# A change to a kernel

A Trainium2 kernel in Tile. Each change is traced through the code before it is run; then its result is given, and at the end why.

## The inputs

From the reference program:

~~~python
D_MODEL = 2048
BATCH = 1
SEQ = 512
DEPTH = 1
ATTN_HEADS = 8
QK_NOPE_DIM = 128
QK_ROPE_DIM = 64
QK_HEAD_DIM = QK_NOPE_DIM + QK_ROPE_DIM
V_HEAD_DIM = 128
Q_LORA_RANK = 512
KV_LORA_RANK = 512
ATTN_WIDTH = ATTN_HEADS * V_HEAD_DIM
ROPE_THETA = 10000.0
Q_BLOCK = 128
LRU_WIDTH = D_MODEL - ATTN_WIDTH
LRU_BLOCKS = 8
LRU_BLOCK_DIM = LRU_WIDTH // LRU_BLOCKS
LRU_C = 8.0
CONV_WIDTH = 4
CONV_LEFT = 2
N_DIRS = 2
D_FF = 4 * D_MODEL
LN_EPS = 1e-5
RMS_EPS = 1e-6
DEEPNORM_ALPHA = (2.0 * DEPTH) ** 0.25
DEEPNORM_BETA = (8.0 * DEPTH) ** -0.25
IN_WIDTH = Q_LORA_RANK + KV_LORA_RANK + QK_ROPE_DIM + 2 * LRU_WIDTH
SPLIT_POINTS = (
    Q_LORA_RANK,
    Q_LORA_RANK + KV_LORA_RANK,
    Q_LORA_RANK + KV_LORA_RANK + QK_ROPE_DIM,
    Q_LORA_RANK + KV_LORA_RANK + QK_ROPE_DIM + LRU_WIDTH,
)
kernel_name = 'bidir_hybrid_mla_rglru_deepnorm'
_first_inputs = setup_inputs
_narrow_inputs = setup_inputs
~~~

The reference program's inputs, by name, type and shape:

~~~text
x: float32 [1, 512, 2048]
positions: int32 [1, 512]
ln_in_g: float32 [2048]
ln_in_b: float32 [2048]
w_in: float32 [1, 2048, 3136]
q_norm_g: float32 [1, 512]
kv_norm_g: float32 [1, 512]
w_uq: float32 [1, 512, 1536]
w_ukv: float32 [1, 512, 2048]
conv_w: float32 [1, 4, 1024]
conv_b: float32 [1, 1024]
rg_w_a: float32 [1, 2, 8, 128, 128]
rg_b_a: float32 [1, 2, 8, 128]
rg_w_i: float32 [1, 2, 8, 128, 128]
rg_b_i: float32 [1, 2, 8, 128]
rg_lambda: float32 [1, 2, 1024]
w_out: float32 [1, 2048, 2048]
ln1_g: float32 [1, 2048]
ln1_b: float32 [1, 2048]
w_up: float32 [1, 2048, 8192]
w_down: float32 [1, 8192, 2048]
ln2_g: float32 [1, 2048]
ln2_b: float32 [1, 2048]
~~~

## The kernel

This version passes the check below.

~~~python
import math
import numpy as np
import concourse.bass as bass
import concourse.tile as tile
from concourse import mybir
from concourse.masks import make_identity
F32 = mybir.dt.float32
F32R = mybir.dt.float32r
I32 = mybir.dt.int32
AF = mybir.ActivationFunctionType
ALU = mybir.AluOpType
AX = mybir.AxisListType.X
PSUM = bass.MemoryType.PSUM
DRAM = bass.MemoryType.DRAM
P = 128
S = 512
D = 2048
KT = D // P
DFF = 8192
NH = 8
LRU = 1024
ALPHA = 2.0 ** 0.25
SCALE = 192.0 ** -0.5
LN_EPS = 1e-5
RMS_EPS = 1e-6
_VECS = [("ln_in_g", 16), ("ln_in_b", 16), ("q_norm_g", 4), ("kv_norm_g", 4), ("conv_w", 32),
         ("conv_b", 8), ("rg_b_a", 16), ("rg_b_i", 16), ("rg_lambda", 16), ("ln1_g", 16),
         ("ln1_b", 16), ("ln2_g", 16), ("ln2_b", 16)]
_COL = {}
_n = 0
for _name, _w in _VECS:
    _COL[_name] = _n
    _n += _w
NVEC = _n
NCONST = 4
PO1, PO2 = 100, 100
XL0, CKV0, KPE0, CQ0, GL0 = 0, 8, 12, 13, 17
def body(tc, x, pos, vecs, consts, w_in, w_uq, w_kn, w_v, w_rg, w_out, w_up, w_down, out):
    nc = tc.nc
    V, A, T, G = nc.vector, nc.scalar, nc.tensor, nc.gpsimd
    class pool:
        def __init__(self, name, side="left", bufs=1, space=None):
            kw = dict(space=space) if space is not None else dict(side=side)
            self.cm = tc.tile_pool(name=name, bufs=bufs, **kw)
            self.p = self.cm.__enter__()
            self.tile = self.p.tile
        def free(self):
            self.cm.__exit__(None, None, None)
    def free(p):
        p.free()
    dram = pool("dram", space=DRAM)
    ps = pool("ps", space=PSUM)
    cp = pool("const")
    wr = pool("wring")
    h_dram = dram.tile([KT, P, S], F32, name="h_dram")
    h1_dram = dram.tile([KT, P, S], F32, name="h1_dram")
    u_dram = [dram.tile([P, 8, 8, S // 2], F32, name=f"u_dram{c}") for c in range(4)]
    vec = cp.tile([P, NVEC], F32, name="vec")
    nc.sync.dma_start(out=vec, in_=vecs)
    con = cp.tile([P, NCONST], F32, name="con")
    nc.sync.dma_start(out=con, in_=consts)
    ident = cp.tile([P, P], F32, name="ident")
    make_identity(nc, ident)
    ones = cp.tile([P, P], F32, name="ones")
    V.memset(ones, 1.0)
    mhalf = cp.tile([P, 4], F32, name="mhalf")
    V.memset(mhalf, -0.5)
    def col(name, k):
        c = _COL[name] + k
        return vec[:, c:c + 1]
    def slab(src, w=1024, dst=None):
        with tc.high_priority(offset=PO1):
            return slab_(src, w, dst)
    def slab_(src, w, dst):
        raw = wr.tile([P, 1024], F32, tag="raw", name="raw", bufs=3)
        nc.sync.dma_start(out=raw[:, :w], in_=src)
        if dst is None:
            hi = wr.tile([P, 1024], F32R, tag="whi", name="whi", bufs=3)
            lo = wr.tile([P, 1024], F32R, tag="wlo", name="wlo", bufs=2)
        else:
            hi, lo = dst
        A.activation(hi[:, :w], raw[:, :w], AF.Copy)
        V.tensor_tensor(out=lo[:, :w], in0=raw[:, :w], in1=hi[:, :w].bitcast(F32), op=ALU.subtract)
        return hi, lo
    def mm3(acc, wh, wl, xh, xl, first, last):
        T.matmul(acc, wh, xh, start=first, stop=False)
        T.matmul(acc, wh, xl, start=False, stop=False)
        T.matmul(acc, wl, xh, start=False, stop=last)
    def linear(slabs, xh, xl, kts, loaded=None):
        acc = ps.tile([P, S], F32, tag="mm", name="mm", bufs=3)
        n = len(kts)
        per = 8
        for s0 in range(0, n, per):
            m = min(per, n - s0)
            wh, wl = loaded[s0 // per] if loaded else slab(slabs[kts[s0] // per], m * P)
            for j in range(m):
                kt = kts[s0 + j]
                mm3(acc, wh[:, j * P:(j + 1) * P], wl[:, j * P:(j + 1) * P], xh[kt], xl[kt],
                    s0 + j == 0, s0 + j == n - 1)
        return acc
    def split(f, hi, lo):
        A.activation(hi, f, AF.Copy)
        V.tensor_tensor(out=lo, in0=f, in1=hi.bitcast(F32), op=ALU.subtract)
    def stats_add(f, stats, j):
        tr = ps.tile([P, 4, P], F32, tag="tr", name="tr", bufs=3)
        for t in range(4):
            T.transpose(out=tr[:, t, :], in_=f[:, t * P:(t + 1) * P], identity=ident)
        for t in range(4):
            V.bn_stats(out=stats[:, t, j, :], in_=tr[:, t, :])
    def to_tokens(f, stats, j):
        tr = ps.tile([P, 4, P], F32, tag="tr", name="tr", bufs=3)
        for t in range(4):
            T.transpose(out=tr[:, t, :], in_=f[:, t * P:(t + 1) * P], identity=ident)
        for t in range(4):
            V.bn_stats(out=stats[:, t, j, :], in_=tr[:, t, :])
        A.activation(f, tr.rearrange("p a b -> p (a b)"), AF.Copy)
    def normalise(R, stats, sp, then):
        mv = aggr(stats, KT, sp)
        rs = rsqrt_cols(mv[:, :, 1], LN_EPS, sp)
        nb = sp.tile([P, 4], F32, name="nb")
        V.scalar_tensor_tensor(out=nb, in0=mv[:, :, 0], scalar=-1.0, in1=rs, op0=ALU.mult, op1=ALU.mult)
        for g in range(0, KT, 4):
            for t in range(4):
                v = R[:, g:g + 4, t, :]
                if t % 2 or g > 0:
                    V.tensor_scalar(out=v, in0=v, scalar1=mv[:, t, 0:1], scalar2=rs[:, t:t + 1],
                                    op0=ALU.subtract, op1=ALU.mult)
                else:
                    A.activation(v, v, AF.Identity, scale=rs[:, t:t + 1], bias=nb[:, t:t + 1])
            for k in range(g, g + 4):
                then(k)
    def affine(k, f, gname, bname):
        tf = to_features(f)
        if k % 2:
            A.activation(f, tf, AF.Identity, scale=col(gname, k), bias=col(bname, k))
        else:
            V.tensor_scalar(out=f, in0=tf, scalar1=col(gname, k), scalar2=col(bname, k),
                            op0=ALU.mult, op1=ALU.add)
    def to_features(f):
        tr = ps.tile([P, 4, P], F32, tag="tr", name="trb", bufs=3)
        for t in range(4):
            T.transpose(out=tr[:, t, :], in_=f[:, t * P:(t + 1) * P], identity=ident)
        return tr.rearrange("p a b -> p (a b)")
    def rsqrt_cols(var, eps, sp):
        ve = sp.tile([P, 4], F32, name="ve")
        V.tensor_scalar(out=ve, in0=var, scalar1=eps, scalar2=None, op0=ALU.add)
        rs = sp.tile([P, 4], F32, name="rs")
        G.tensor_tensor(out=rs, in0=ve, in1=mhalf, op=ALU.pow)
        return rs
    def bcast(c4, sp):
        bc = ps.tile([P, S], F32, tag="tr", name="bc", bufs=3)
        for t in range(4):
            dg = sp.tile([P, P], F32, tag="dg", name="dg", bufs=2)
            V.tensor_scalar(out=dg, in0=ident, scalar1=c4[:, t:t + 1], scalar2=None, op0=ALU.mult)
            T.matmul(bc[:, t * P:(t + 1) * P], ones, dg, start=True, stop=True)
        return bc
    def aggr(stats, n, sp):
        mv = sp.tile([P, 4, 2], F32, name="mv")
        for t in range(4):
            V.bn_aggr(out=mv[:, t, :], in_=stats[:, t, :n, :])
        return mv
    cn_p = pool("cn")
    lat = {n: cn_p.tile([P, 4, S], F32R, name=n) for n in ("cqh", "cql", "ckh", "ckl")}
    cqh, cql, ckh, ckl = ([lat[n][:, k] for k in range(4)] for n in ("cqh", "cql", "ckh", "ckl"))
    ctab = cn_p.tile([P, S], F32, name="ctab")
    stab = cn_p.tile([P, S], F32, name="stab")
    KA = cn_p.tile([P, S], F32R, name="KA")
    KB = cn_p.tile([P, S], F32R, name="KB")
    yl_p = pool("yl", "right")
    ylru = [yl_p.tile([P, S], F32, name=f"ylru{k}") for k in range(8)]
    h_p = pool("h", "right")
    hh = [h_p.tile([P, S], F32R, name=f"hh{k}") for k in range(KT)]
    hl = [h_p.tile([P, S], F32R, name=f"hl{k}") for k in range(KT)]
    ORDER = "x0 k0 k1 x1 k2 k3 x2 p0 q0 x3 q1 q2 x4 q3 g0 x5 g1 g2 x6 g3 x7 g4 g5 g6 g7".split()
    BASE = {"x": XL0, "k": CKV0, "p": KPE0, "q": CQ0, "g": GL0}
    order_n = [BASE[w[0]] + int(w[1]) for w in ORDER]
    HS = S // 2
    st_p = pool("start", "right")
    xt = [st_p.tile([P, D], F32, name=f"x{t}") for t in range(4)]
    def x_load(t):
        for c in range(2):
            nc.sync.dma_start(out=xt[t][:, c * 1024:(c + 1) * 1024],
                              in_=x[t * P:(t + 1) * P, c * 1024:(c + 1) * 1024])
    NG = 3
    spare = [tuple(lat[n][:, 2 * g:2 * g + 2].rearrange("p a b -> p (a b)") for n in nn)
             for nn in (("cqh", "cql"), ("ckh", "ckl")) for g in range(2)]
    sl = {}
    def g_slab(n, hf):
        m = order_n[n]
        sl[n, hf] = slab_(w_in[2 * m + hf], 1024, None if hf == 0 and n < 2 else spare.pop(0))
    x_load(0)
    x_load(1)
    for n in range(NG):
        g_slab(n, 0)
    x_load(2)
    for n in range(NG):
        g_slab(n, 1)
    x_load(3)
    for th in range(2):
        for t in (2 * th, 2 * th + 1):
            st = st_p.tile([P, 4, 6], F32, name="st", bufs=2)
            for c in range(4):
                V.bn_stats(out=st[:, c, :], in_=xt[t][:, c * S:(c + 1) * S])
            mv = st_p.tile([P, 2], F32, name="mvx", bufs=2)
            V.bn_aggr(out=mv, in_=st)
            ve = st_p.tile([P, 1], F32, name="vex", bufs=2)
            V.tensor_scalar(out=ve, in0=mv[:, 1:2], scalar1=LN_EPS, scalar2=None, op0=ALU.add)
            rs = st_p.tile([P, 1], F32, name="rsx", bufs=2)
            G.tensor_tensor(out=rs, in0=ve, in1=mhalf[:, 0:1], op=ALU.pow)
            for c in range(2):
                v = xt[t][:, c * 1024:(c + 1) * 1024]
                V.tensor_scalar(out=v, in0=v, scalar1=mv[:, 0:1], scalar2=rs,
                                op0=ALU.subtract, op1=ALU.mult)
        hs = slice(th * HS, (th + 1) * HS)
        for k in range(KT):
            tr = ps.tile([P, 2, P], F32, tag="tr", name="trx", bufs=3)
            for t in range(2):
                T.transpose(out=tr[:, t, :], in_=xt[2 * th + t][:, k * P:(k + 1) * P], identity=ident)
            hf = st_p.tile([P, HS], F32, name="hf", bufs=16)
            A.activation(hf, tr.rearrange("p a b -> p (a b)"), AF.Identity,
                         scale=col("ln_in_g", k), bias=col("ln_in_b", k))
            split(hf, hh[k][:, hs], hl[k][:, hs])
            nc.sync.dma_start(out=h_dram[k][:, hs], in_=hf)
    zpre = {}
    zacc = [ps.tile([P, S], F32, tag="mm", name="mm", bufs=3) for _ in range(NG)]
    for th in range(2):
        hs = slice(th * HS, (th + 1) * HS)
        for hf in range(2):
            for j in range(8):
                k = 8 * hf + j
                ws = slice(j * P, (j + 1) * P)
                for n in range(NG):
                    wh, wl = sl[n, hf]
                    o = zacc[n][:, hs]
                    T.matmul(o, wh[:, ws], hh[k][:, hs], start=th == 0 and k == 0, stop=False)
                    T.matmul(o, wh[:, ws], hl[k][:, hs], start=False, stop=False)
                    T.matmul(o, wl[:, ws], hh[k][:, hs], start=False, stop=th == 1 and k == KT - 1)
    for n in range(NG):
        zpre[order_n[n]] = zacc[n]
    free(st_p)
    wk = pool("work", "right")
    posi = wk.tile([P, S], I32, tag="gelu", name="posi", bufs=2)
    nc.sync.dma_start(out=posi, in_=pos)
    ang = wk.tile([P, S], F32, tag="a2", name="ang", bufs=2)
    V.tensor_copy(out=ang, in_=posi)
    V.tensor_scalar(out=ang, in0=ang, scalar1=con[:, 0:1], scalar2=None, op0=ALU.mult)
    nrd = wk.tile([P, S], F32, tag="hb", name="nrd", bufs=2)
    MAGIC = 12582912.0
    V.tensor_scalar(out=nrd, in0=ang, scalar1=1.0 / (2 * math.pi), scalar2=MAGIC,
                    op0=ALU.mult, op1=ALU.add)
    V.tensor_scalar(out=nrd, in0=nrd, scalar1=-MAGIC, scalar2=None, op0=ALU.add)
    c1, c2 = 6.25, 0.033203125
    c3 = 2 * math.pi - c1 - c2
    for c in (c1, c2, c3):
        V.scalar_tensor_tensor(out=ang, in0=nrd, scalar=-c, in1=ang, op0=ALU.mult, op1=ALU.add)
    V.tensor_scalar(out=ang, in0=ang, scalar1=3.1415925, scalar2=-3.1415925,
                    op0=ALU.min, op1=ALU.max)
    A.activation(nrd, ang, AF.Abs)
    A.activation(stab, ang, AF.Sin)
    A.activation(ctab, nrd, AF.Sin, scale=-1.0, bias=con[:, 2:3])
    V.tensor_scalar(out=stab, in0=stab, scalar1=con[:, 1:2], scalar2=None, op0=ALU.mult)
    def rotary(acc, o, wp):
        z = wp.tile([P, S], F32, tag="rz", name="rz")
        A.activation(z, acc, AF.Copy)
        zs = wp.tile([P, S], F32, tag="rzs", name="rzs")
        for q in range(4):
            nc.sync.dma_start(out=zs[q * 32:(q + 1) * 32], in_=z[(q ^ 1) * 32:(q ^ 1) * 32 + 32])
        V.tensor_tensor(out=z, in0=z, in1=ctab, op=ALU.mult)
        V.tensor_tensor(out=zs, in0=zs, in1=stab, op=ALU.mult)
        V.tensor_tensor(out=o, in0=z, in1=zs, op=ALU.add)
    lamv = vec[:, _COL["rg_lambda"]:_COL["rg_lambda"] + 16]
    sp_ = {n: cp.tile([P, 16], F32, name="sp_" + n) for n in "abcde"}
    V.tensor_scalar(out=sp_["a"], in0=lamv, scalar1=-1.0, scalar2=None, op0=ALU.mult)
    V.tensor_tensor(out=sp_["b"], in0=sp_["a"], in1=lamv, op=ALU.min)
    V.tensor_scalar(out=sp_["a"], in0=sp_["a"], scalar1=0.0, scalar2=None, op0=ALU.max)
    V.memset(sp_["c"], math.e)
    G.tensor_tensor(out=sp_["d"], in0=sp_["c"], in1=sp_["b"], op=ALU.pow)
    V.tensor_scalar(out=sp_["b"], in0=sp_["d"], scalar1=2.0, scalar2=None, op0=ALU.add)
    V.reciprocal(out=sp_["b"], in_=sp_["b"])
    V.tensor_tensor(out=sp_["b"], in0=sp_["d"], in1=sp_["b"], op=ALU.mult)
    V.tensor_tensor(out=sp_["c"], in0=sp_["b"], in1=sp_["b"], op=ALU.mult)
    V.memset(sp_["d"], 1.0 / 19)
    for m in (17, 15, 13, 11, 9, 7, 5, 3, 1):
        V.tensor_tensor(out=sp_["d"], in0=sp_["d"], in1=sp_["c"], op=ALU.mult)
        V.tensor_scalar(out=sp_["d"], in0=sp_["d"], scalar1=1.0 / m, scalar2=None, op0=ALU.add)
    V.tensor_tensor(out=sp_["d"], in0=sp_["d"], in1=sp_["b"], op=ALU.mult)
    V.scalar_tensor_tensor(out=sp_["a"], in0=sp_["d"], scalar=2.0, in1=sp_["a"],
                           op0=ALU.mult, op1=ALU.add)
    sp8 = cp.tile([P, 16], F32, name="sp8")
    V.tensor_scalar(out=sp8, in0=sp_["a"], scalar1=8.0, scalar2=None, op0=ALU.mult)
    sp8n = cp.tile([P, 16], F32, name="sp8n")
    V.tensor_scalar(out=sp8n, in0=sp_["a"], scalar1=-8.0, scalar2=None, op0=ALU.mult)
    zslabs = {}
    def z_load(n):
        zslabs[n] = [slab(w_in[2 * n]), slab(w_in[2 * n + 1])]
    def z_tile(n):
        if n in zpre:
            return zpre.pop(n)
        return linear([w_in[2 * n], w_in[2 * n + 1]], hh, hl, range(KT))
    xps = {}
    def lru_in(b):
        acc = z_tile(XL0 + b)
        xp = wk.tile([P, S + 4], F32, tag="xp", name="xp", bufs=2)
        V.memset(xp[:, 0:2], 0.0)
        V.memset(xp[:, S + 2:S + 4], 0.0)
        A.activation(xp[:, 2:S + 2], acc, AF.Copy)
        xps[b] = xp
    def lru_block(b):
        xp = xps.pop(b)
        xc = wk.tile([P, S], F32, tag="xc", name="xc", bufs=2)
        V.tensor_scalar(out=xc, in0=xp[:, 0:S], scalar1=col("conv_w", b), scalar2=None, op0=ALU.mult)
        for tap in range(1, 4):
            V.scalar_tensor_tensor(out=xc, in0=xp[:, tap:tap + S], scalar=col("conv_w", tap * 8 + b),
                                   in1=xc, op0=ALU.mult, op1=ALU.add)
        V.tensor_scalar(out=xc, in0=xc, scalar1=col("conv_b", b), scalar2=None, op0=ALU.add)
        xh = wk.tile([P, S], F32R, tag="xch", name="xch")
        xl = wk.tile([P, S], F32R, tag="xcl", name="xcl")
        split(xc, xh, xl)
        wh, wl = slab(w_rg[b], 512)
        r, i, a = {}, {}, {}
        for d in range(2):
            for g, (dst, bn) in enumerate(((r, "rg_b_a"), (i, "rg_b_i"))):
                gp = ps.tile([P, S], F32, tag="sc", name="gp", bufs=2)
                j = (2 * d + g) * P
                mm3(gp, wh[:, j:j + P], wl[:, j:j + P], xh, xl, True, True)
                dst[d] = wk.tile([P, S], F32, tag="ri"[g], name="ri", bufs=2)
                A.activation(dst[d], gp, AF.Sigmoid, bias=col(bn, d * 8 + b))
        th = {}
        for d in range(2):
            V.tensor_tensor(out=i[d], in0=i[d], in1=xc, op=ALU.mult)
            th[d] = wk.tile([P, S], F32, tag="th", name="th", bufs=2)
            A.activation(th[d], r[d], AF.Tanh, scale=sp8[:, d * 8 + b:d * 8 + b + 1])
        for d in range(2):
            a[d] = r[d]
            A.activation(a[d], r[d], AF.Exp, scale=sp8n[:, d * 8 + b:d * 8 + b + 1])
        hd = {}
        for d in range(2):
            a2 = wk.tile([P, S], F32, tag="a2", name="a2", bufs=2)
            A.activation(a2, a[d], AF.Square)
            V.scalar_tensor_tensor(out=th[d], in0=a2, scalar=1.0, in1=th[d], op0=ALU.add, op1=ALU.mult)
        for d in range(2):
            A.activation(th[d], th[d], AF.Sqrt)
            V.tensor_tensor(out=i[d], in0=i[d], in1=th[d], op=ALU.mult)
            hd[d] = ylru[b] if d == 0 else wk.tile([P, S], F32, tag="hb", name="hb", bufs=2)
            if d == 0:
                V.tensor_tensor_scan(out=hd[d], data0=a[d], data1=i[d], initial=0.0,
                                     op0=ALU.mult, op1=ALU.add)
            else:
                V.tensor_tensor_scan(out=hd[d][:, ::-1], data0=a[d][:, ::-1], data1=i[d][:, ::-1],
                                     initial=0.0, op0=ALU.mult, op1=ALU.add)
        V.tensor_tensor(out=ylru[b], in0=hd[0], in1=hd[1], op=ALU.add)
    craw = {}
    def latent_in(n0, k, who):
        if k == 0:
            craw[who] = [wk.tile([P, 4, 4, 6], F32, tag="cst", name="cst")]
        acc = z_tile(n0 + k)
        c = wk.tile([P, S], F32, tag=f"craw{k}", name="craw")
        A.activation(c, acc, AF.Copy)
        stats_add(c, craw[who][0], k)
        craw[who].append(c)
    def latent_norm(who, gname, ch, cl):
        st, raw = craw[who][0], craw[who][1:]
        mv = aggr(st, 4, wk)
        ms = wk.tile([P, 4], F32, tag="ms", name="msq")
        V.tensor_tensor(out=ms, in0=mv[:, :, 0], in1=mv[:, :, 0], op=ALU.mult)
        V.tensor_tensor(out=ms, in0=ms, in1=mv[:, :, 1], op=ALU.add)
        rs = rsqrt_cols(ms, RMS_EPS, wk)
        bc = bcast(rs, wk)
        for k in range(4):
            V.scalar_tensor_tensor(out=raw[k], in0=raw[k], scalar=col(gname, k), in1=bc,
                                   op0=ALU.mult, op1=ALU.mult)
            split(raw[k], ch[k], cl[k])
    def gate_in(b):
        acc = z_tile(GL0 + b)
        g = wk.tile([P, S], F32, tag="gelu", name="gelu", bufs=2)
        A.activation(g, acc, AF.Gelu_apprx_tanh)
        V.tensor_tensor(out=ylru[b], in0=g, in1=ylru[b], op=ALU.mult)
    pend = []
    for step, what in enumerate(ORDER):
        c, k = what[0], int(what[1])
        if c == "x":
            lru_in(k)
            pend.append((step + 2, k))
        elif c == "k":
            latent_in(CKV0, k, "k")
            if k == 3:
                latent_norm("k", "kv_norm_g", ckh, ckl)
        elif c == "q":
            latent_in(CQ0, k, "q")
            if k == 3:
                latent_norm("q", "q_norm_g", cqh, cql)
        elif c == "p":
            ko = wk.tile([P, S], F32, tag="ko", name="ko")
            rotary(z_tile(KPE0), ko, wk)
            split(ko, KA, KB)
        else:
            gate_in(k)
        while pend and pend[0][0] <= step:
            lru_block(pend.pop(0)[1])
    free(wk)
    free(h_p)
    ya_p = pool("ya", "right")
    yah = [ya_p.tile([P, S], F32R, name=f"yah{k}") for k in range(8)]
    yal = [ya_p.tile([P, S], F32R, name=f"yal{k}") for k in range(8)]
    at = pool("attn", "right")
    def v_pair(hp):
        vh = at.tile([P, 4, 256], F32R, tag="vh", name="vh", bufs=2)
        vl = at.tile([P, 4, 256], F32R, tag="vl", name="vl", bufs=2)
        wh, wl = slab(w_v[hp])
        for t in range(0, 4, 2):
            acc = ps.tile([P, S], F32, tag="mm", name="mmv", bufs=3)
            for u in range(2):
                sl = slice((t + u) * P, (t + u + 1) * P)
                o = acc[:, u * 256:(u + 1) * 256]
                for k in range(4):
                    ws = slice(k * 256, (k + 1) * 256)
                    T.matmul(o, ckh[k][:, sl], wh[:, ws], start=(k == 0 and u == 0), stop=False)
                    T.matmul(o, ckl[k][:, sl], wh[:, ws], start=False, stop=False)
                    T.matmul(o, ckh[k][:, sl], wl[:, ws], start=False, stop=(k == 3 and u == 1))
            split(acc, vh[:, t:t + 2, :].rearrange("p a b -> p (a b)"),
                  vl[:, t:t + 2, :].rearrange("p a b -> p (a b)"))
        return vh, vl
    vs, Qs, qk, pqs = {}, {}, {}, {}
    def q_pe(hp):
        acc = linear([w_uq[8 + hp]], cqh, cql, range(4))
        qo = at.tile([P, S], F32, tag="f", name="qo", bufs=2)
        rotary(acc, qo, at)
        for u in range(2):
            q = at.tile([P, S], F32R, tag="Q", name="Q", bufs=4)
            a0, b0 = u * 64, (1 - u) * 64
            A.activation(q[a0:a0 + 64], qo[a0:a0 + 64], AF.Copy)
            V.tensor_tensor(out=q[b0:b0 + 64], in0=qo[a0:a0 + 64],
                            in1=q[a0:a0 + 64].bitcast(F32), op=ALU.subtract)
            Qs[2 * hp + u] = q
    def proj(hd):
        ops = []
        for wsrc, xh, xl in ((w_uq[hd], cqh, cql), (w_kn[hd], ckh, ckl)):
            acc = linear([wsrc], xh, xl, range(4))
            hi = at.tile([P, S], F32R, tag="qkh", name="qkh", bufs=4)
            lo = at.tile([P, S], F32R, tag="qkl", name="qkl", bufs=4)
            A.activation(hi, acc, AF.Copy)
            V.tensor_tensor(out=lo, in0=acc, in1=hi.bitcast(F32), op=ALU.subtract)
            ops += [hi, lo]
        qk[hd] = ops
    def scores(hd):
        qh, ql, kh, kl = qk.pop(hd)
        Q = Qs.pop(hd)
        pq = []
        for t in range(4):
            sl = slice(t * P, (t + 1) * P)
            sc = ps.tile([P, S], F32, tag="sc", name="scr", bufs=2)
            T.matmul(sc, qh[:, sl], kh, start=True, stop=False)
            T.matmul(sc, qh[:, sl], kl, start=False, stop=False)
            T.matmul(sc, ql[:, sl], kh, start=False, stop=False)
            T.matmul(sc, Q[:, sl], KA, start=False, stop=False)
            T.matmul(sc, Q[:, sl], KB, start=False, stop=True)
            mx = at.tile([P, 1], F32, tag="mx", name="mx", bufs=4)
            V.reduce_max(out=mx, in_=sc, axis=AX)
            nm = at.tile([P, 1], F32, tag="nm", name="nm", bufs=4)
            V.tensor_scalar(out=nm, in0=mx, scalar1=-SCALE, scalar2=None, op0=ALU.mult)
            p = at.tile([P, S], F32, tag="p", name="p", bufs=8)
            sm = at.tile([P, 1], F32, tag="sm", name="sm", bufs=4)
            A.activation(p, sc, AF.Exp, bias=nm, scale=SCALE, accum_out=sm)
            rc = at.tile([P, 1], F32, tag="rc", name="rc", bufs=4)
            V.reciprocal(out=rc, in_=sm)
            V.tensor_scalar(out=p, in0=p, scalar1=rc, scalar2=None, op0=ALU.mult)
            pq.append(p)
        pqs[hd] = pq
    def weighted(hd):
        vh, vl = vs[hd // 2]
        vo = (hd % 2) * P
        pq = pqs.pop(hd)
        pth, ptl = [], []
        for kt in range(4):
            tr = ps.tile([P, S], F32, tag="tr", name="trp", bufs=3)
            for t in range(4):
                T.transpose(out=tr[:, t * P:(t + 1) * P], in_=pq[t][:, kt * P:(kt + 1) * P],
                            identity=ident)
            pth.append(at.tile([P, S], F32R, tag="pth", name="pth", bufs=5))
            ptl.append(at.tile([P, S], F32R, tag="ptl", name="ptl", bufs=5))
            split(tr, pth[kt], ptl[kt])
        acc = ps.tile([P, S], F32, tag="mm", name="mmo", bufs=3)
        for kt in range(4):
            mm3(acc, vh[:, kt, vo:vo + P], vl[:, kt, vo:vo + P], pth[kt], ptl[kt],
                kt == 0, kt == 3)
        split(acc, yah[hd], yal[hd])
    def prep(hd):
        if hd < NH:
            proj(hd)
            if hd % 2 == 0:
                q_pe(hd // 2)
                vs[hd // 2] = v_pair(hd // 2)
    prep(0)
    scores(0)
    prep(1)
    for hd in range(NH):
        if hd + 1 < NH:
            scores(hd + 1)
        weighted(hd)
        prep(hd + 2)
    free(at)
    free(cn_p)
    ta_p = pool("topsA")
    oph, opf, opl = {}, {}, {}
    def op_tiles(p, names):
        for n in names:
            oph[n] = p.tile([P, 8, HS], F32R, name=n + "h")
            opf[n] = p.tile([P, 8, HS], F32, name=n + "l")
            opl[n] = opf[n].bitcast(F32R)
    op_tiles(ta_p, ("T1", "T2"))
    r_p = pool("r")
    R = r_p.tile([P, KT, 4, P], F32, name="R")
    r = [R[:, k].rearrange("p a b -> p (a b)") for k in range(KT)]
    ly = pool("ly", "right")
    ylh, yll = [], []
    for b in range(8):
        hi = ly.tile([P, S], F32R, name=f"ylh{b}")
        lo = ly.tile([P, S], F32R, name=f"yll{b}")
        split(ylru[b], hi, lo)
        ylh.append(hi)
        yll.append(lo)
    yh, yl = yah + ylh, yal + yll
    order = list(range(8, 16)) + list(range(8))
    st1 = r_p.tile([P, 4, KT, 6], F32, name="st1")
    for n in range(KT):
        hres = ly.tile([P, S], F32, tag="hres", name="hres", bufs=3)
        nc.sync.dma_start(out=hres, in_=h_dram[n])
        acc = linear([w_out[2 * n], w_out[2 * n + 1]], yh, yl, order)
        V.scalar_tensor_tensor(out=r[n], in0=hres, scalar=ALPHA, in1=acc, op0=ALU.mult, op1=ALU.add)
        to_tokens(r[n], st1, n)
    free(ly)
    free(ya_p)
    free(yl_p)
    b_p = pool("bops", "right")
    op_tiles(b_p, ("B11", "X4", "B21", "B22", "T3"))
    BLK = {(0, 0): "B11", (0, 1): "X4", (1, 0): "B21", (1, 1): "B22"}
    o_p = pool("outs", "right")
    def h1_out(k):
        affine(k, r[k], "ln1_g", "ln1_b")
        for t in range(2):
            n = BLK[k // 8, t]
            split(r[k][:, t * HS:(t + 1) * HS], oph[n][:, k % 8], opl[n][:, k % 8])
        nc.sync.dma_start(out=h1_dram[k], in_=r[k])
    normalise(R, st1, r_p, h1_out)
    def mm_blocks(acc, wh, wl, hf, j):
        ws = slice(j * P, (j + 1) * P)
        for t in range(2):
            b = BLK[hf, t]
            o = acc[:, t * HS:(t + 1) * HS]
            first, last = hf == 0 and j == 0, hf == 1 and j == 7
            T.matmul(o, wh[:, ws], oph[b][:, j], start=first and t == 0, stop=False)
            T.matmul(o, wh[:, ws], opl[b][:, j], start=False, stop=False)
            T.matmul(o, wl[:, ws], oph[b][:, j], start=False, stop=last and t == 1)
    def classic(slabs, evac, between=()):
        between = list(between)
        for n in range(2):
            acc = ps.tile([P, S], F32, tag="mm", name="mm", bufs=3)
            for hf in range(2):
                wh, wl = slab(slabs[2 * n + hf])
                for j in range(8):
                    mm_blocks(acc, wh, wl, hf, j)
                if between:
                    between.pop(0)()
            evac(n, acc)
    def up_out(ch, o):
        V.tensor_tensor(out=o[:, 4:7:2, :], in0=o[:, 1:4:2, :], in1=o[:, 0:2, :], op=ALU.subtract)
        V.tensor_tensor(out=o[:, 5, :], in0=o[:, 3, :], in1=o[:, 4, :], op=ALU.subtract)
        V.tensor_tensor(out=o[:, 7, :], in0=o[:, 2, :], in1=o[:, 5, :], op=ALU.subtract)
        nc.sync.dma_start(out=u_dram[ch // 8][:, ch % 8], in_=o)
    def up_evac(o, n, acc):
        t = o[:, 2 * n:2 * n + 2, :].rearrange("p a b -> p (a b)")
        A.activation(t, acc, AF.Relu)
        A.activation(t, t, AF.Square)
    def o_tile():
        return o_p.tile([P, 8, HS], F32, tag="uo", name="uo", bufs=2)
    NCL = 2
    NG = 3
    os_ = [o_tile(), o_tile()]
    acc = [ps.tile([P, S], F32, tag="mm", name="mm", bufs=3) for _ in range(NG)]
    spare = [(oph[n][:, 4 * g:4 * g + 4, :].rearrange("p j s -> p (j s)"),
              opl[n][:, 4 * g:4 * g + 4, :].rearrange("p j s -> p (j s)"))
             for n in ("T1", "T2") for g in range(2)]
    sl = {}
    for hf in range(2):
        for n in range(NG):
            if hf == 0 and n < 2:
                sl[n, hf] = slab(w_up[2 * n + hf])
            else:
                sl[n, hf] = slab(w_up[2 * n + hf], dst=spare.pop(0))
    for hf in range(2):
        for j in range(8):
            for n in range(NG):
                mm_blocks(acc[n], *sl[n, hf], hf, j)
    for n in range(NG):
        up_evac(os_[n // 2], n % 2, acc[n])
        if n % 2 == 1:
            up_out(n // 2, os_[n // 2])
    for n in range(NG, 2 * NCL):
        if n % 2 == 0 and n > NG:
            os_.append(o_tile())
        acc = ps.tile([P, S], F32, tag="mm", name="mm", bufs=3)
        for hf in range(2):
            wh, wl = slab(w_up[2 * n + hf])
            for j in range(8):
                mm_blocks(acc, wh, wl, hf, j)
        up_evac(os_[n // 2], n % 2, acc)
        if n % 2 == 1:
            up_out(n // 2, os_[n // 2])
    hv = R.rearrange("p k a b -> p k (a b)")
    for g in range(0, 8, 4):
        b11, b12 = hv[:, g:g + 4, :HS], hv[:, g:g + 4, HS:]
        b21, b22 = hv[:, 8 + g:12 + g, :HS], hv[:, 8 + g:12 + g, HS:]
        for o, x, y, n in ((b11, b12, b11, "T1"), (b12, b22, b12, "T3"), (b22, b22, b11, "T2"),
                           (b21, b21, b22, "X4")):
            V.tensor_tensor(out=o, in0=x, in1=y, op=ALU.subtract)
            split(o, oph[n][:, g:g + 4, :], opl[n][:, g:g + 4, :])
    free(r_p)
    ws_p = pool("ws")
    lon = [0]
    def wsplit(f):
        with tc.high_priority(offset=PO2):
            return wsplit_(f)
    def wsplit_(f):
        hi = wr.tile([P, 1024], F32R, tag="whi", name="whi", bufs=3)
        lon[0] += 1
        if lon[0] % 3:
            lo = wr.tile([P, 1024], F32R, tag="wlo", name="wlo", bufs=2)
        else:
            lo = ws_p.tile([P, 1024], F32R, tag="wlo", name="wlo")
        split(f, hi, lo)
        return hi, lo
    def wraw(k):
        if k % 7 < 3:
            return wr.tile([P, 1024], F32, tag="raw", name="raw", bufs=3)
        return ws_p.tile([P, 1024], F32, tag="raw", name="raw", bufs=4)
    rawn = [0]
    def wload(src):
        t = wraw(rawn[0])
        rawn[0] += 1
        nc.sync.dma_start(out=t, in_=src)
        return t
    def product(acc, w, n, first):
        wh, wl = w
        sk = dict(skip_group_check=not first)
        for j in range(8):
            ws = slice(j * P, (j + 1) * P)
            T.matmul(acc, wh[:, ws], oph[n][:, j], start=first and j == 0, stop=False, **sk)
            T.matmul(acc, wh[:, ws], opl[n][:, j], start=False, stop=False, **sk)
            T.matmul(acc, wl[:, ws], oph[n][:, j], start=False, stop=j == 7, **sk)
    def tt(o, x, y, op):
        V.tensor_tensor(out=o, in0=x, in1=y, op=op)
    def winograd(slabs, evac, hook=lambda n: None):
        a11 = wload(slabs[0])
        a21 = wload(slabs[2])
        a22 = wload(slabs[3])
        a12 = wload(slabs[1])
        bank = lambda tag, bufs: ps.tile([P, HS], F32, tag=tag, name="st_" + tag, bufs=bufs)
        half = lambda n: ws_p.tile([P, HS], F32, tag=n, name=n, bufs=2)
        a, b, c, d = bank("mm", 3), bank("sc", 2), bank("tr", 3), bank("mm", 3)
        s1, s7 = half("s1"), half("s7")
        product(a, wsplit(a11), "B11", True)
        hook("B11")
        A.activation(s1, a, AF.Copy)
        tt(a11, a11, a21, ALU.subtract)
        product(b, wsplit(a11), "T3", True)
        A.activation(s7, b, AF.Copy)
        tt(a21, a21, a22, ALU.add)
        product(c, wsplit(a21), "T1", True)
        tt(s7, s7, c, ALU.add)
        product(b, wsplit(a22), "X4", False)
        hook("X4")
        tt(a11, a22, a11, ALU.subtract)
        product(a, wsplit(a12), "B21", False)
        hook("B21")
        evac("c11", a, None)
        tt(a12, a12, a11, ALU.subtract)
        product(c, wsplit(a12), "B22", False)
        hook("B22")
        product(d, wsplit(a11), "T2", True)
        tt(s1, s1, d, ALU.add)
        evac("c21", s1, b)
        evac("c12", s1, c)
        evac("c22", s1, s7)
    def u_load(c, name, op):
        q = ("B11", "B12", "B21", "B22", "T1", "T2", "T3", "T4").index(name)
        for g in range(2):
            js = slice(4 * g, 4 * g + 4)
            t = opf[op][:, js, :]
            nc.sync.dma_start(out=t, in_=u_dram[c][:, js, q, :])
            f = lambda x: x[:, js, :].rearrange("p j s -> p (j s)")
            split(t.rearrange("p j s -> p (j s)"), f(oph[op]), f(opl[op]))
    def next_ops(c):
        return lambda n: u_load(c, "B12" if n == "X4" else n, n)
    for ch in range(NCL, DFF // 256):
        o = o_tile()
        def evac(which, x, y):
            t = o[:, 2 * int(which[1]) + int(which[2]) - 3, :]
            if y is not None:
                tt(t, x, y, ALU.add)
                x = t
            A.activation(t, x, AF.Relu)
            A.activation(t, t, AF.Square)
        winograd([w_up[4 * ch + i] for i in range(4)], evac,
                 *([next_ops(0)] if ch == DFF // 256 - 1 else ()))
        up_out(ch, o)
    free(o_p)
    NCH = 4
    r_p = pool("r2")
    R = r_p.tile([P, KT, 4, P], F32, name="R2")
    r = [R[:, k].rearrange("p a b -> p (a b)") for k in range(KT)]
    rp = [R[:, 2 * i:2 * i + 2].rearrange("p n a b -> p (n a b)").rearrange("p (q s) -> p q s", q=4)
          for i in range(KT // 2)]
    st2 = r_p.tile([P, 4, KT, 6], F32, name="st2")
    def r_init(i):
        for k in (2 * i, 2 * i + 1):
            nc.sync.dma_start(out=r[k], in_=h1_dram[k])
            A.activation(r[k], r[k], AF.Copy, scale=ALPHA)
    NCL2 = 1
    for c in range(NCH):
        if c == 0:
            r_init(0)
        for i in range(KT // 2):
            sl = [w_down[(c * KT + 2 * i) * 2 + q] for q in range(4)]
            if i < NCL2:
                def evac(n, acc):
                    tt(r[2 * i + n], r[2 * i + n], acc, ALU.add)
                classic(sl, evac, [lambda n=n: u_load(c, n, n) for n in ("T3", "T1", "T2")] if i == 0 else ())
                if i == NCL2 - 1:
                    u_load(c, "T4", "X4")
            else:
                q = rp[i]
                def evac(which, x, y):
                    t = q[:, 2 * int(which[1]) + int(which[2]) - 3, :]
                    if which == "c11":
                        tt(t, t, x, ALU.add)
                    elif which == "c22":
                        tt(y, y, x, ALU.add)
                        tt(t, t, y, ALU.add)
                    else:
                        tt(t, t, y, ALU.add)
                        tt(t, t, x, ALU.add)
                def prev_stats(n, i=i):
                    if n == "B21" and i > 0:
                        for k in (2 * i - 2, 2 * i - 1):
                            to_tokens(r[k], st2, k)
                hook = () if c + 1 < NCH and i < KT // 2 - 1 else \
                    (next_ops(c + 1),) if c + 1 < NCH else (prev_stats,)
                winograd(sl, evac, *hook)
            if c == 0 and i + 1 < KT // 2:
                r_init(i + 1)
    for k in (KT - 2, KT - 1):
        to_tokens(r[k], st2, k)
    def h2_out(k):
        affine(k, r[k], "ln2_g", "ln2_b")
        nc.sync.dma_start(out=out[k], in_=r[k])
    normalise(R, st2, r_p, h2_out)
    free(r_p)
    free(ws_p)
    free(ta_p)
    free(b_p)
    free(wr)
    free(cp)
    free(ps)
    free(dram)
def _slabs(w):
    k, n = w.shape
    kt = k // P
    a = w.reshape(kt, P, n // P, P).transpose(2, 1, 0, 3)
    per = min(8, kt)
    a = a.reshape(n // P, P, kt // per, per * P).transpose(0, 2, 1, 3)
    return np.ascontiguousarray(a.reshape(-1, P, per * P))
def kernel(**inputs):
    import concourse.bacc as _bacc
    from concourse.bass_utils import run_bass_kernel_spmd as _run
    I = {k: np.asarray(v) for k, v in inputs.items()}
    cols = {}
    for name, w in _VECS:
        cols[name] = I[name].reshape(w, P).T
    vecs = np.ascontiguousarray(np.concatenate([cols[n] for n, _ in _VECS], axis=1))
    inv = (10000.0 ** (-np.arange(0, 64, 2) / 64.0)).astype(np.float32)
    consts = np.zeros((P, NCONST), np.float32)
    consts[:, 0] = np.tile(inv, 4)
    consts[:, 1] = np.where(np.arange(P) % 64 < 32, -1.0, 1.0)
    consts[:, 2] = np.float32(math.pi / 2)
    w = I["w_in"][0]
    cq, ckv, kpe, xl, gl = np.split(w, (512, 1024, 1088, 2112), axis=1)
    w_in = _slabs(np.concatenate([xl, ckv, kpe, kpe, cq, gl], axis=1))
    uq = I["w_uq"][0].reshape(512, NH, 192)
    w_uq = _slabs(np.concatenate([uq[:, :, :128].reshape(512, 1024),
                                  uq[:, :, 128:].reshape(512, 512)], axis=1))
    ukv = I["w_ukv"][0].reshape(512, NH, 256)
    w_kn = _slabs(ukv[:, :, :128].reshape(512, 1024))
    w_v = np.ascontiguousarray(ukv[:, :, 128:].reshape(4, P, 4, 256).transpose(2, 1, 0, 3)
                               .reshape(4, P, 1024))
    rg = np.stack([I["rg_w_a"][0], I["rg_w_i"][0]], axis=1)
    w_rg = np.ascontiguousarray(rg.transpose(2, 3, 0, 1, 4).reshape(8, P, 512))
    down = np.ascontiguousarray(I["w_down"][0].reshape(4, 8, 2, P, D).transpose(0, 2, 1, 3, 4)).reshape(4, D, D)
    arrays = {
        "x": np.ascontiguousarray(I["x"][0]),
        "pos": np.ascontiguousarray(np.broadcast_to(I["positions"][0][None], (P, S))),
        "vecs": vecs, "consts": consts, "w_in": w_in, "w_uq": w_uq, "w_kn": w_kn, "w_v": w_v,
        "w_rg": w_rg, "w_out": _slabs(I["w_out"][0]), "w_up": _slabs(I["w_up"][0]),
        "w_down": np.concatenate([_slabs(down[c]) for c in range(4)], axis=0),
    }
    nc = _bacc.Bacc("TRN2", target_bir_lowering=False, num_devices=1)
    args = [nc.dram_tensor(f"in_{k}", a.shape, mybir.dt.from_np(a.dtype), kind="ExternalInput").ap()
            for k, a in arrays.items()]
    args.append(nc.dram_tensor("out", (KT, P, S), F32, kind="ExternalOutput").ap())
    with tile.TileContext(nc) as tc:
        body(tc, *args)
    r = _run(nc, [{f"in_{k}": a for k, a in arrays.items()}], core_ids=[0])
    o = r.results[0]["out"].reshape(D, S)
    return np.ascontiguousarray(o.T).reshape(1, S, D)
~~~

## The check

Each version is built for the chip and then run in the instruction-level simulator with its race detector on. The run must end, and the outputs must be finite and agree with the reference within bounds. A version can fail by a data race, a semaphore race, a deadlock, NaN or inf, wrong values, a read of memory that it has not written, or a refusal by the build. The simulator fills memory that was never written with NaN and refuses most reads of bytes that still belong to an earlier tile. Tile gives a tile its slot at its first write; tiles of one tag take their slots in the order in which the code first writes them, while other ready work may be reordered; a deadlock over slots is found when the kernel is built. The race detector takes semaphore waits and drains, with what follows from them, as order. Queue order serves between TensorE's matmuls and transposes, except in the row-tile case below; on another engine it does not order a compute instruction's write after an earlier compute instruction's read, whatever the distance. It also counts as data races, when nothing orders them, two engines on one PSUM bank and 32-partition quadrant, reads included; two matmuls from different row tiles of one tiling mode into one bank and quadrant; and two Pool instructions in which different Q7 cores both read or both write the same 16 partitions, the cores being counted from each operand's start partition. A wait on an engine's compute instruction covers its earlier compute instructions. Most reads of SBUF or PSUM bytes last written under another tensor's name are refused, padding included.

## Change 1, to the kernel above

~~~diff
--- before.py
+++ after.py
@@ -107,28 +107,34 @@
             T.transpose(out=tr[:, t, :], in_=f[:, t * P:(t + 1) * P], identity=ident)
         for t in range(4):
             V.bn_stats(out=stats[:, t, j, :], in_=tr[:, t, :])
-    def to_tokens(f, stats, j):
-        tr = ps.tile([P, 4, P], F32, tag="tr", name="tr", bufs=3)
-        for t in range(4):
+    def to_tokens(f, stats, j, t0=0):
+        nt = f.shape[-1] // P
+        tr = ps.tile([P, nt, P], F32, tag="tr", name="tr", bufs=3)
+        for t in range(nt):
             T.transpose(out=tr[:, t, :], in_=f[:, t * P:(t + 1) * P], identity=ident)
-        for t in range(4):
-            V.bn_stats(out=stats[:, t, j, :], in_=tr[:, t, :])
+        for t in range(nt):
+            V.bn_stats(out=stats[:, t0 + t, j, :], in_=tr[:, t, :])
         A.activation(f, tr.rearrange("p a b -> p (a b)"), AF.Copy)
-    def normalise(R, stats, sp, then):
-        mv = aggr(stats, KT, sp)
-        rs = rsqrt_cols(mv[:, :, 1], LN_EPS, sp)
-        nb = sp.tile([P, 4], F32, name="nb")
+    def normalise(R, stats, sp, th, then):
+        mv = sp.tile([P, 2, 2], F32, name="mvh", bufs=2)
+        for u in range(2):
+            V.bn_aggr(out=mv[:, u, :], in_=stats[:, 2 * th + u, :KT, :])
+        ve = sp.tile([P, 2], F32, name="veh", bufs=2)
+        V.tensor_scalar(out=ve, in0=mv[:, :, 1], scalar1=LN_EPS, scalar2=None, op0=ALU.add)
+        rs = sp.tile([P, 2], F32, name="rsh", bufs=2)
+        G.tensor_tensor(out=rs, in0=ve, in1=mhalf[:, 0:2], op=ALU.pow)
+        nb = sp.tile([P, 2], F32, name="nbh", bufs=2)
         V.scalar_tensor_tensor(out=nb, in0=mv[:, :, 0], scalar=-1.0, in1=rs, op0=ALU.mult, op1=ALU.mult)
         for g in range(0, KT, 4):
-            for t in range(4):
-                v = R[:, g:g + 4, t, :]
-                if t % 2 or g > 0:
-                    V.tensor_scalar(out=v, in0=v, scalar1=mv[:, t, 0:1], scalar2=rs[:, t:t + 1],
+            for u in range(2):
+                v = R[:, g:g + 4, 2 * th + u, :]
+                if u or g > 0:
+                    V.tensor_scalar(out=v, in0=v, scalar1=mv[:, u, 0:1], scalar2=rs[:, u:u + 1],
                                     op0=ALU.subtract, op1=ALU.mult)
                 else:
-                    A.activation(v, v, AF.Identity, scale=rs[:, t:t + 1], bias=nb[:, t:t + 1])
+                    A.activation(v, v, AF.Identity, scale=rs[:, u:u + 1], bias=nb[:, u:u + 1])
             for k in range(g, g + 4):
-                then(k)
+                then(k, th)
     def affine(k, f, gname, bname):
         tf = to_features(f)
         if k % 2:
@@ -137,8 +143,9 @@
             V.tensor_scalar(out=f, in0=tf, scalar1=col(gname, k), scalar2=col(bname, k),
                             op0=ALU.mult, op1=ALU.add)
     def to_features(f):
-        tr = ps.tile([P, 4, P], F32, tag="tr", name="trb", bufs=3)
-        for t in range(4):
+        nt = f.shape[-1] // P
+        tr = ps.tile([P, nt, P], F32, tag="tr", name="trb", bufs=3)
+        for t in range(nt):
             T.transpose(out=tr[:, t, :], in_=f[:, t * P:(t + 1) * P], identity=ident)
         return tr.rearrange("p a b -> p (a b)")
     def rsqrt_cols(var, eps, sp):
@@ -507,7 +514,10 @@
             oph[n] = p.tile([P, 8, HS], F32R, name=n + "h")
             opf[n] = p.tile([P, 8, HS], F32, name=n + "l")
             opl[n] = opf[n].bitcast(F32R)
-    op_tiles(ta_p, ("T1", "T2"))
+    op_tiles(ta_p, ("B11", "B21", "T3"))
+    def parts(name):
+        return [(oph[name][:, 4 * g:4 * g + 4, :].rearrange("p j s -> p (j s)"),
+                 opl[name][:, 4 * g:4 * g + 4, :].rearrange("p j s -> p (j s)")) for g in range(2)]
     r_p = pool("r")
     R = r_p.tile([P, KT, 4, P], F32, name="R")
     r = [R[:, k].rearrange("p a b -> p (a b)") for k in range(KT)]
@@ -522,26 +532,47 @@
     yh, yl = yah + ylh, yal + yll
     order = list(range(8, 16)) + list(range(8))
     st1 = r_p.tile([P, 4, KT, 6], F32, name="st1")
-    for n in range(KT):
+    NL = 2
+    TH = [slice(0, HS), slice(HS, S)]
+    BLK = {(0, 0): "B11", (0, 1): "X4", (1, 0): "B21", (1, 1): "B22"}
+    def h1_out(k, th):
+        f = r[k][:, TH[th]]
+        affine(k, f, "ln1_g", "ln1_b")
+        n = BLK[k // 8, th]
+        split(f, oph[n][:, k % 8], opl[n][:, k % 8])
+        nc.sync.dma_start(out=h1_dram[k][:, TH[th]], in_=f)
+    for n in range(KT - NL):
         hres = ly.tile([P, S], F32, tag="hres", name="hres", bufs=3)
         nc.sync.dma_start(out=hres, in_=h_dram[n])
         acc = linear([w_out[2 * n], w_out[2 * n + 1]], yh, yl, order)
         V.scalar_tensor_tensor(out=r[n], in0=hres, scalar=ALPHA, in1=acc, op0=ALU.mult, op1=ALU.add)
         to_tokens(r[n], st1, n)
+    lw, lres = {}, {}
+    keep = parts("T3")
+    for n in range(KT - NL, KT):
+        for q in (1, 0):
+            lw[n, q] = slab(w_out[2 * n + q], dst=keep.pop(0) if n == KT - 1 else None)
+        lres[n] = ly.tile([P, S], F32, tag="hres", name="hres", bufs=3)
+        nc.sync.dma_start(out=lres[n], in_=h_dram[n])
+    for th in range(2):
+        if th == 1:
+            normalise(R, st1, r_p, 0, h1_out)
+        for n in range(KT - NL, KT):
+            acc = ps.tile([P, HS], F32, tag="mm", name="mmh", bufs=3)
+            for i, kt in enumerate(order):
+                wh, wl = lw[n, kt // 8]
+                ws = slice((kt % 8) * P, (kt % 8 + 1) * P)
+                mm3(acc, wh[:, ws], wl[:, ws], yh[kt][:, TH[th]], yl[kt][:, TH[th]], i == 0, i == KT - 1)
+            V.scalar_tensor_tensor(out=r[n][:, TH[th]], in0=lres[n][:, TH[th]], scalar=ALPHA, in1=acc,
+                                   op0=ALU.mult, op1=ALU.add)
+            to_tokens(r[n][:, TH[th]], st1, n, 2 * th)
     free(ly)
     free(ya_p)
     free(yl_p)
     b_p = pool("bops", "right")
-    op_tiles(b_p, ("B11", "X4", "B21", "B22", "T3"))
-    BLK = {(0, 0): "B11", (0, 1): "X4", (1, 0): "B21", (1, 1): "B22"}
+    op_tiles(b_p, ("X4", "B22", "T1", "T2"))
     o_p = pool("outs", "right")
-    def h1_out(k):
-        affine(k, r[k], "ln1_g", "ln1_b")
-        for t in range(2):
-            n = BLK[k // 8, t]
-            split(r[k][:, t * HS:(t + 1) * HS], oph[n][:, k % 8], opl[n][:, k % 8])
-        nc.sync.dma_start(out=h1_dram[k], in_=r[k])
-    normalise(R, st1, r_p, h1_out)
+    normalise(R, st1, r_p, 1, h1_out)
     def mm_blocks(acc, wh, wl, hf, j):
         ws = slice(j * P, (j + 1) * P)
         for t in range(2):
@@ -577,9 +608,7 @@
     NG = 3
     os_ = [o_tile(), o_tile()]
     acc = [ps.tile([P, S], F32, tag="mm", name="mm", bufs=3) for _ in range(NG)]
-    spare = [(oph[n][:, 4 * g:4 * g + 4, :].rearrange("p j s -> p (j s)"),
-              opl[n][:, 4 * g:4 * g + 4, :].rearrange("p j s -> p (j s)"))
-             for n in ("T1", "T2") for g in range(2)]
+    spare = [parts("T3")[0]] + parts("T1") + [parts("T3")[1]]
     sl = {}
     for hf in range(2):
         for n in range(NG):
@@ -587,10 +616,15 @@
                 sl[n, hf] = slab(w_up[2 * n + hf])
             else:
                 sl[n, hf] = slab(w_up[2 * n + hf], dst=spare.pop(0))
-    for hf in range(2):
-        for j in range(8):
+    for th in range(2):
+        for k in range(KT):
+            b, ws = BLK[k // 8, th], slice((k % 8) * P, (k % 8 + 1) * P)
             for n in range(NG):
-                mm_blocks(acc[n], *sl[n, hf], hf, j)
+                wh, wl = sl[n, k // 8]
+                o = acc[n][:, TH[th]]
+                T.matmul(o, wh[:, ws], oph[b][:, k % 8], start=th == 0 and k == 0, stop=False)
+                T.matmul(o, wh[:, ws], opl[b][:, k % 8], start=False, stop=False)
+                T.matmul(o, wl[:, ws], oph[b][:, k % 8], start=False, stop=th == 1 and k == KT - 1)
     for n in range(NG):
         up_evac(os_[n // 2], n % 2, acc[n])
         if n % 2 == 1:
@@ -715,13 +749,38 @@
         for k in (2 * i, 2 * i + 1):
             nc.sync.dma_start(out=r[k], in_=h1_dram[k])
             A.activation(r[k], r[k], AF.Copy, scale=ALPHA)
+    def last_pair(slabs):
+        keep = parts("T3") + parts("T1")
+        lw = [slab(x, dst=y) for x, y in zip(slabs, keep)]
+        for th in range(2):
+            if th == 1:
+                normalise(R, st2, r_p, 0, h2_out)
+            for n in range(2):
+                k = KT - 2 + n
+                acc = ps.tile([P, HS], F32, tag="mm", name="mmh", bufs=3)
+                for hf in range(2):
+                    wh, wl = lw[2 * n + hf]
+                    b = BLK[hf, th]
+                    for j in range(8):
+                        ws = slice(j * P, (j + 1) * P)
+                        mm3(acc, wh[:, ws], wl[:, ws], oph[b][:, j], opl[b][:, j],
+                            hf == 0 and j == 0, hf == 1 and j == 7)
+                f = r[k][:, TH[th]]
+                tt(f, f, acc, ALU.add)
+                to_tokens(f, st2, k, 2 * th)
+    def h2_out(k, th):
+        f = r[k][:, TH[th]]
+        affine(k, f, "ln2_g", "ln2_b")
+        nc.sync.dma_start(out=out[k][:, TH[th]], in_=f)
     NCL2 = 1
     for c in range(NCH):
         if c == 0:
             r_init(0)
         for i in range(KT // 2):
             sl = [w_down[(c * KT + 2 * i) * 2 + q] for q in range(4)]
-            if i < NCL2:
+            if c == NCH - 1 and i == KT // 2 - 1:
+                last_pair(sl)
+            elif i < NCL2:
                 def evac(n, acc):
                     tt(r[2 * i + n], r[2 * i + n], acc, ALU.add)
                 classic(sl, evac, [lambda n=n: u_load(c, n, n) for n in ("T3", "T1", "T2")] if i == 0 else ())
@@ -740,7 +799,9 @@
                         tt(t, t, y, ALU.add)
                         tt(t, t, x, ALU.add)
                 def prev_stats(n, i=i):
-                    if n == "B21" and i > 0:
+                    if n == "X4" and i == KT // 2 - 2:
+                        u_load(c, "B12", "X4")
+                    if n == "B21":
                         for k in (2 * i - 2, 2 * i - 1):
                             to_tokens(r[k], st2, k)
                 hook = () if c + 1 < NCH and i < KT // 2 - 1 else \
@@ -748,12 +809,7 @@
                 winograd(sl, evac, *hook)
             if c == 0 and i + 1 < KT // 2:
                 r_init(i + 1)
-    for k in (KT - 2, KT - 1):
-        to_tokens(r[k], st2, k)
-    def h2_out(k):
-        affine(k, r[k], "ln2_g", "ln2_b")
-        nc.sync.dma_start(out=out[k], in_=r[k])
-    normalise(R, st2, r_p, h2_out)
+    normalise(R, st2, r_p, 1, h2_out)
     free(r_p)
     free(ws_p)
     free(ta_p)
~~~

### Trace

1. The hunks, in order.
- `to_tokens` takes `t0` and sizes its `tr` tile from `f`.
- `normalise` works on one token half, with small `mvh`/`veh`/`rsh`/`nbh` tiles, bufs=2.
- `to_features` is sized from `f`.
- `ta_p` now holds B11, B21, T3; `parts` is new.
- The w_out loop stops at n=13. n=14,15 run by halves with kept slabs, two in the ring and two in T3, and `normalise(...,0,...)` comes between.
- `b_p` holds X4, B22, T1, T2.
- The w_up start uses T3/T1 as `spare`, th outermost.
- `last_pair` and `h2_out(k, th)` are new; `last_pair` replaces the product for c=3, i=7.
- `prev_stats` gains a load of B12 at i=6 and loses `i > 0`.
- The tail `to_tokens` loop is removed, and `normalise(R, st2, r_p, 1, h2_out)` remains.

2. Helper shapes. For `r[n][:, TH[1]]`, `f.shape[-1]` is 256, so nt=2, and with t0=2 the statistics go to `stats[:, 2:4, j, :]`. The PSUM tile is [P,2,128], 1 KiB in a padded bank of tag `tr`. `A.activation(f, tr...)` matches at 256 columns. For n=0..13, nt=4 and t0=0. The Pool operand `mhalf[:, 0:2]` is SBUF and written by the memset. Legal.

3. SBUF at the new peak, in `ly`, per partition.
- const: 768+32+512+512+32+320+64+64=2304.
- wring: 12288+12288+8192=32768.
- ta_p: 3 x 16384=49152.
- r_p: R 32768, st1 1536, small tiles 8 x 32=256, together 34560.
- Right side: yl 16384, ya 32768, ly 32768+6144=38912, together 88064.

The sum is 206848. The Trainium skill's SBUF page gives 224 KiB minus 16 KiB scratch, about 208 KiB, so about 6,000 bytes are left. Later, ta+b is 48+64 KiB, the same as the earlier 32+80.

4. Can the kept w_out slabs block the ring? n=14 takes `whi` twice and `wlo` twice. n=15 takes only `raw`, with q=1 into T3 part 0 and q=0 into T3 part 1. No further ring `lo` is needed before the th=1 products that release them. The first w_up `lo` waits on those products, which are earlier code and need nothing from w_up. `hres` has 3 slots and 2 are held. No cycle.

5. Indices of the split w_out. `order` begins at kt=8, so `lw[n,1]` with columns 0..127 is read first; kt=15 uses columns 896..1023; the last, kt=7, uses `lw[n,0]`. `start` is at i=0 and `stop` at i=15, in one bank per acc. Correct.

6. Does `normalise(...,0,...)` read anything not ready? It reads `st1[:, 0:2, :16, :]`: n=0..13 come from the full calls, n=14,15 from th=0. R halves t=0,1 are token-major for all 16 k. Outputs go to B11 (k<8) and B21 (k>=8), both in `ta_p`, which already exists. The th=1 half goes to X4 and B22, made before the second call. `h1_dram[k]` gets both halves before `r_init` reads it. Closed.

7. w_up start. At th=0, k=0 `start=True` writes columns 0..255. The PSUM page of the Trainium skill says this clears the written-bits of the whole 2 KiB bank, so at th=1, k=0 `start=False` finds clear bits in columns 256..511 and overwrites. No second start clears a partial sum. The last matmul is th=1, k=15, and `up_evac` then reads a full bank. Slabs: `spare` gives T3[0] to (2,0), T1[0] to (0,1), T1[1] to (1,1), T3[1] to (2,1). T3 is overwritten only after the n=15 products that read it, an order Tile tracks. The true T3 and T1 operands are written afterwards, in the `hv` loop.

8. Operands of `last_pair` at c=3, i=7. `BLK` wants B11, X4 (as B12), B21, B22. Those of c=3 were loaded by `next_ops(3)` in c=2, i=7. `u_load(c, "T4", "X4")` replaced X4 at i=0. The new hook at i=6, n="X4", fires after `product(b, ..., "X4", False)` and loads B12 back. T3 and T1 become weight slabs after their i=6 products; `lw[2*n+hf]` matches the order of `sl`. Operands are right.

9. Who writes `st2` and the token layout for each k in the last chunk? `to_tokens(r[k], st2, k)` is called in `prev_stats` at n="B21" with k in (2i-2, 2i-1). For c=3 the winograd trips are i=1..6, since i=0 goes to `classic` and i=7 to `last_pair`.
- i=1: k=0,1.
- i=3: k=4,5.
- i=6: k=10,11.

`last_pair` sets `k = KT - 2 + n`, so k=14,15, for both halves.

10. Are k=12 and 13 covered elsewhere? Previously the i=7 winograd called `prev_stats` and gave (12,13), and the tail loop gave (14,15). Now i=7 takes no hook: the call is `last_pair(sl)`, whose body calls `to_tokens` only for its own k. The removed tail loop covered 14,15 only. The i=6 `evac` adds into `rp[6]`, which is r[12], r[13], with no statistics. In chunks c=0..2 no `to_tokens` on `st2` exists. So `st2[:, :, 12:14, :]` has no writer at all: 4 x 2 x 6 floats per partition.

11. Who reads them? At th==1 in `last_pair`, `normalise(R, st2, r_p, 0, h2_out)` runs `V.bn_aggr(out=mv[:, u, :], in_=stats[:, 2 * th + u, :KT, :])` with KT=16, so j=12 and 13 are read for tokens t=0 and 1. The `st2` tile is fresh in pool `r2`, without a memset. Those bytes are either never written (NaN in the simulator) or last written under another tile's name. Both are a read of memory this tile never wrote. It is independent of schedule.

12. Consequences behind it. A NaN mean and variance would pass through `rs` to every output column. r[12] and r[13] would also be still feature-major when `normalise` scales them. Both come after the read in step 11.

13. Weighing. Space, ring order, PSUM bits and operand reloads close. The certain fault is the missing statistics for k=12,13, first met at `bn_aggr` in `last_pair`. The forecast is a failure by a read of unwritten bytes; NaN in the output is the less likely label for the same fault.

Verdict before the run: it reads memory that it has not written, or goes out of bounds (chance of passing: 3 in 100).

### Result

The version read memory that it had not written, or went out of bounds.

~~~text
RuntimeError: Attempt to read data for sbuf tensor st2_13751 (id: 1596) accessed memory that's potentially conflicting with
  - uo_13488 (line 606, 
~~~

## Trying a fix

Steps 10 and 11 found it: `st2_13751` is the `st2` whose entries for k=12 and 13 no call writes. The other tensor, `uo_13488`, owns the number 606, where the message is cut; it comes from the freed pool `outs`, whose space `r2` partly reuses.

~~~diff
--- before.py
+++ after.py
@@ -755,4 +755,6 @@
         for th in range(2):
             if th == 1:
+                for k in (KT - 4, KT - 3):
+                    to_tokens(r[k], st2, k)
                 normalise(R, st2, r_p, 0, h2_out)
             for n in range(2):
~~~

The two added calls use full width, so nt=4 writes all four token entries of `st2` for k=12 and 13 and turns both rows token-major before either `normalise`. They follow the i=6 `evac`, whose additions Tile tracks. They add two `tr` tiles in the three existing slots and no SBUF. The tail after the old failure is untested: reloaded X4 and the half-width output. Its indices agree on recount, so passing is likely. Chance of passing: 92 in 100.

The patched version passed the check.

The run confirms the cure: the added `to_tokens` calls write the missing statistics and turn both rows before either `normalise`, and the tail passes too, simulated only and not run on a chip. Nothing of the change is given up. The calls stand ahead of the th=1 products in program order, though only `normalise` needs them. The start of `last_pair` would be another place for them; no run tried it.

## Why change 1 failed

The deciding rule comes from the check's text: most reads of bytes that were never written, or were last written under another tensor's name, are refused. Before the change, the i=7 winograd's hook covered k=12,13 and the tail loop 14,15, so `bn_aggr` found every entry of `st2` written. By the code, a chip would aggregate stale bytes and scale feature-major data, giving wrong output (not run).

The trace in hindsight. The forecast was right, and by the real cause. Steps 9 to 11 decided it. One wording in step 3 is too strong: 206848 bytes is the sum of the `ly` stage, which the change enlarged, but not the kernel's peak. The same count gives 211712 bytes in the unchanged attention stage and 208896 with `ws` and `r2` open, both still under about 212,800. The result settles which of step 11's two cases applies: the bytes were last written under another tile's name. The closures on space, ring order and written-bits fit the passing of the patched version, which keeps those lines.

To carry over. When a loop's last trip is replaced by a special routine and its work for the previous trip was done in a hook, list every index that the hook, the routine and the removed tail each covered, and compare the list with the range the final reader takes.
